# A change to a kernel

A Trainium2 kernel in Tile for eight cores. Each change is traced through the code before it is run; then its result is given, and at the end why.

## The inputs

From the reference program:

~~~python
D_MODEL = 2048
BATCH = 1
SEQ = 256
DEPTH = 1
CONV_CH = D_MODEL // 2
CONV_K = 31
HEAD_DIM = 128
HEADS_PER_GROUP = 4
DILATED_GROUPS = ((128, 1), (512, 4), (2048, 16))
N_GROUPS = len(DILATED_GROUPS)
N_ATTN_HEADS = HEADS_PER_GROUP * N_GROUPS
ATTN_WIDTH = N_ATTN_HEADS * HEAD_DIM
ATTN_OUT_WIDTH = HEADS_PER_GROUP * HEAD_DIM
BAND_BLOCK = 128
OFF_Q = 2 * CONV_CH
OFF_K = OFF_Q + ATTN_WIDTH
OFF_V = OFF_K + ATTN_WIDTH
OFF_G = OFF_V + ATTN_WIDTH
IN_COLS = OFF_G + 2 * D_MODEL
PEER_HEADS = 8
PEER_NKEYS = 128
PEER_EXPERTS = PEER_NKEYS * PEER_NKEYS
PEER_TOPK = 16
PEER_QDIM = 256
PEER_HALF = PEER_QDIM // 2
PEER_CHUNK = 128
EPS = 1e-6
kernel_name = "hybrid_conv_dilatedattn_peer_adaln"
_drawn_inputs = setup_float32
def setup_float32(seed: int = 0) -> dict:
    key = jax.random.key(0)
    ks = jax.random.split(key, 24)
    D, L = D_MODEL, DEPTH
    nrm = lambda k, shape, s: jax.random.normal(k, shape, jnp.float32) * s
    return {
        "x": nrm(ks[0], (BATCH, SEQ, D), 1.0),
        "c": nrm(ks[1], (BATCH, D), 1.0),
        "norm1_g": 1.0 + nrm(ks[2], (L, D), 0.02),
        "norm2_g": 1.0 + nrm(ks[3], (L, D), 0.02),
        "w_ada": nrm(ks[4], (L, D, 6 * D), 0.5 * D ** -0.5),
        "b_ada": nrm(ks[5], (L, 6 * D), 0.01),
        "w_in": nrm(ks[6], (L, D, IN_COLS), D ** -0.5),
        "conv_dw": nrm(ks[7], (L, CONV_K, CONV_CH), CONV_K ** -0.5),
        "conv_db": nrm(ks[8], (L, CONV_CH), 0.01),
        "conv_ln_g": 1.0 + nrm(ks[9], (L, CONV_CH), 0.02),
        "conv_ln_b": nrm(ks[10], (L, CONV_CH), 0.01),
        "w_conv_out": nrm(ks[11], (L, CONV_CH, D), CONV_CH ** -0.5),
        "b_conv_out": nrm(ks[12], (L, D), 0.01),
        "q_norm_g": 1.0 + nrm(ks[13], (L, N_ATTN_HEADS, HEAD_DIM), 0.02),
        "k_norm_g": 1.0 + nrm(ks[14], (L, N_ATTN_HEADS, HEAD_DIM), 0.02),
        "w_attn_o": nrm(ks[15], (L, ATTN_OUT_WIDTH, D), ATTN_OUT_WIDTH ** -0.5),
        "w_out": nrm(ks[16], (L, D, D), D ** -0.5),
        "peer_w_q": nrm(ks[17], (L, D, PEER_HEADS * PEER_QDIM), D ** -0.5),
        "peer_sub_keys": nrm(ks[18], (L, PEER_HEADS, 2, PEER_NKEYS, PEER_HALF), PEER_HALF ** -0.5),
        "peer_w_up": nrm(ks[19], (L, PEER_EXPERTS, D), D ** -0.5),
        "peer_w_down": nrm(ks[20], (L, PEER_EXPERTS, D), PEER_HEADS ** -0.5),
    }
def setup_float32(seed=0):
    import zlib
    import numpy as np
    out = dict(_drawn_inputs(seed))
    spreads = {}
    factors = {'norm1_g': 8.0,
     'norm2_g': 22.509,
     'b_ada': 6.273,
     'conv_db': 35.296,
     'conv_ln_g': 25.219,
     'conv_ln_b': 52.955,
     'b_conv_out': 37.258,
     'q_norm_g': 8.0,
     'k_norm_g': 8.0}
    for name, (base, spread) in spreads.items():
        noise = np.random.default_rng([zlib.crc32(name.encode()), seed]).standard_normal(out[name].shape)
        drawn = base * np.exp(spread * noise) if base else spread * noise
        out[name] = __import__('jax').numpy.asarray(drawn.astype(out[name].dtype))
    for name, factor in factors.items():
        out[name] = (out[name] * factor).astype(out[name].dtype)
    return out
def setup_inputs():
    return {k: jnp.asarray(v).astype(jnp.bfloat16) for k, v in setup_float32(0).items()}
~~~

## The kernel

This version passes the check below. Parts that the changes do not touch are left out, as marked.

~~~python
import contextlib
import concourse.bass as bass
from concourse import mybir
from concourse.masks import make_identity
G8 = [list(range(8))]
E8 = ("core_a", "core_b", "hbm")
F32 = mybir.dt.float32
F16 = mybir.dt.float16
BF = mybir.dt.bfloat16
I32 = mybir.dt.int32
U32 = mybir.dt.uint32
A = mybir.ActivationFunctionType
O = mybir.AluOpType
AX = mybir.AxisListType
EPS = 1e-6
DEPTH = 4
OFF_Q, OFF_K, OFF_V, OFF_G = 2048, 3584, 5120, 6656
def input_shard_spec():
    return {
        "norm2_g": (None, E8),
        "conv_dw": (None, None, E8),
        "conv_db": (None, E8),
# ... lines 23 to 32 left out
    }
def exchange(tc, items):
    with tc.collective(replica_groups=G8, shared_outs=[it[0] for it in items], sems=len(items)) as cc:
        incs = []
        for sem, (o, i, kind, pat) in zip(cc.sems, items):
            incs.append(cc.remote_dma_broadcast_einops(o, i, remote_sem=sem, **{kind: pat}))
        return [cc.wait_inc(sem, inc, acquire=[it[0]]) for sem, inc, it in zip(cc.sems, incs, items)]
def kernel(tc, ins, outs):
    nc = tc.nc
    ET = mybir.EngineType
    with tc.manual_schedule(engines={ET.PE, ET.DVE, ET.Activation, ET.SP}):
        _body(tc, ins, outs)
def _body(tc, ins, outs):
    nc = tc.nc
    V, S, P, T = nc.vector, nc.scalar, nc.gpsimd, nc.tensor
    flight, holds = [], []
    def behind(i, other, why):
        tc.add_manual_dep(i.ins, other.ins.name, mybir.DependencyInfo(mybir.DependencyClass.Sync, mybir.DependencyReason.DATA), reason=why)
    depth = [DEPTH]
    def load(out, in_):
        i = nc.sync.dma_start(out=out, in_=in_)
        if len(flight) >= depth[0]:
            behind(i, flight[-depth[0]], "load depth")
        while holds:
            behind(i, holds.pop(), "exchange first")
        flight.append(i)
    def rsqrt(o, x_, tmp, n):
        V.tensor_single_scalar(tmp[:, 0:n].bitcast(I32), x_.bitcast(I32), 1, op=O.arith_shift_right)
        V.tensor_scalar(o.bitcast(I32), tmp[:, 0:n].bitcast(I32), -1.0, 1597463007.0, op0=O.mult, op1=O.add)
        for _ in range(2):
            V.tensor_tensor(tmp[:, 0:n], o, o, op=O.mult)
            V.scalar_tensor_tensor(tmp[:, 0:n], tmp[:, 0:n], -0.5, x_, op0=O.mult, op1=O.mult)
            V.scalar_tensor_tensor(o, tmp[:, 0:n], 1.5, o, op0=O.add, op1=O.mult)
    out = outs[0]
    with contextlib.ExitStack() as es:
        cst = es.enter_context(tc.sbuf_pool(name="cst", bufs=1))
        big = es.enter_context(tc.sbuf_pool(name="big", bufs=1))
        upp = es.enter_context(tc.sbuf_pool(name="upp", bufs=1))
        act = es.enter_context(tc.sbuf_pool(name="act", bufs=1))
        sm = es.enter_context(tc.sbuf_pool(name="sm", bufs=1))
        ps = es.enter_context(tc.psum_pool(name="ps", bufs=1))
        K = 1024
        def pa(name, bufs=4):
            return ps.tile([128, 512], F32, name=name, tag="a", bufs=bufs)
        def ptr(name, dt=F16):
            return ps.tile([128, 1024], dt, name=name, tag="t", bufs=2)
        def pss(name, shape=(128, 512), dt=F32):
            return ps.tile(list(shape), dt, name=name, tag="s", bufs=2)
        cT = cst.tile([128, 16], BF, name="cT")
        nc.sync.dma_start(out=cT[:], in_=ins["c"][0].rearrange("(p j) -> p j", p=128))
        xv = ins["x"][0].rearrange("(a p) d -> p a d", p=128)
        x = act.tile([128, 2, 2048], BF, name="x", offset=0)
        for a_ in range(2):
            for h in range(2):
                nc.scalar.dma_start(out=x[:, a_, h * 1024:(h + 1) * 1024], in_=xv[:, a_, h * 1024:(h + 1) * 1024])
        vecB = cst.tile([34, 128], BF, name="vecB")
        nc.scalar.dma_start(out=vecB[0:31, :], in_=ins["conv_dw"][0])
        nc.scalar.dma_start(out=vecB[31:32, :], in_=ins["conv_db"][:, :])
        nc.scalar.dma_start(out=vecB[32:33, :], in_=ins["conv_ln_g"][:, :])
        nc.scalar.dma_start(out=vecB[33:34, :], in_=ins["conv_ln_b"][:, :])
        wada = ins["w_ada"][0].rearrange("(p j) n -> p j n", p=128)
        ada = [upp.tile([128, 16, 256], BF, name=f"ada{c}", offset=c * 8 * K) for c in range(5)]
        def load_ada(c):
            for h in range(4):
                load(ada[c][:, h * 4:h * 4 + 4], wada[:, h * 4:h * 4 + 4, bass.ds(pid * 256 + c * 2048, 256)])
        wao = big.tile([128, 4, 256], BF, name="wao", offset=60 * K)
        load(wao[:], ins["w_attn_o"][0].rearrange("(r p) n -> p r n", p=128))
        sdma = nc.sync.dma_start
        pid = nc.partition_id()
        vecA = cst.tile([16, 128], BF, name="vecA")
        sdma(out=vecA[:], in_=ins["norm1_g"][0].rearrange("(j p) -> j p", p=128))
        bad = cst.tile([6, 256], BF, name="bad")
        sdma(out=bad[:], in_=ins["b_ada"][0].rearrange("(ch f) -> ch f", ch=6)[:, bass.ds(pid * 256, 256)])
        load_ada(0)
        load_ada(1)
        unit = nc.snap(pid % 6) if hasattr(nc, "snap") else pid % 6
        par = pid % 2
        grp = unit // 2
        win = ins["w_in"][0].rearrange("(k p) n -> p k n", p=128)
        def load_w(dst, col, w=256, step=4):
            for h in range(0, 16, step):
                load(dst[:, h:h + step], win[:, h:h + step, bass.ds(col, w)])
        wg = big.tile([128, 2, 16, 128], BF, name="wg", offset=0)
        wqk = big.tile([128, 16, 512], BF, name="wqk", offset=8 * K)
        wv = big.tile([128, 16, 256], BF, name="wv", offset=24 * K)
        wgt = big.tile([128, 2, 16, 256], BF, name="wgt", offset=32 * K)
# ... lines 119 to 123 left out
        vecC = cst.tile([8, 128], BF, name="vecC")
        sdma(out=vecC[0:2, :], in_=ins["norm2_g"][0].rearrange("(j p) -> j p", p=128))
        sdma(out=vecC[2:4, :], in_=ins["b_conv_out"][0].rearrange("(j p) -> j p", p=128))
        sdma(out=vecC[4:6, :], in_=ins["q_norm_g"][0, bass.ds(unit * 2, 2), :])
        sdma(out=vecC[6:8, :], in_=ins["k_norm_g"][0, bass.ds(unit * 2, 2), :])
        skey = sm.tile([128, 2, 128], BF, name="skey")
        sdma(out=skey[:], in_=ins["peer_sub_keys"][0, 0].rearrange("a n e -> n a e"))
# ... lines 131 to 133 left out
        wco = big.tile([128, 8, 256], BF, name="wco", offset=56 * K)
        for h in range(2):
            load(wco[:, h * 4:h * 4 + 4], ins["w_conv_out"][0].rearrange("(r p) n -> p r n", p=128)[:, h * 4:h * 4 + 4])
        xo = sm.tile([128, 2, 256], BF, name="xo")
        sdma(out=xo[:], in_=xv[:, :, bass.ds(pid * 256, 256)])
# ... lines 139 to 141 left out
        id32 = cst.tile([128, 128], F32, name="id32")
        make_identity(nc, id32[:])
        iota = cst.tile([128, 128], F16, name="iota")
        P.iota(iota[:], pattern=[[1, 128]], base=0, channel_multiplier=0, allow_small_or_imprecise_dtypes=True)
        dist = act.tile([128, 512], I32, name="dist", offset=24 * K)
        P.iota(dist[:].rearrange("p (a b) -> p a b", a=2), pattern=[[128, 2], [-1, 256]], base=0, channel_multiplier=1)
        id16 = cst.tile([128, 128], F16, name="id16")
        V.tensor_copy(id16[:], id32[:])
        idb = cst.tile([128, 128], BF, name="idb")
        V.tensor_copy(idb[:], id32[:])
        ones = cst.tile([128, 128], F32, name="ones")
        V.memset(ones[:], 1.0)
        wrm = cst.tile([128, 512], BF, name="wrm")
        V.memset(wrm[:], 0.5)
        def warm(n, pool=pa):
            pw = pool("pw")
            for _ in range(n):
                T.matmul(pw[:], idb[:], wrm[:], start=True, stop=True)
        u = sm.tile([128, 286], F16, name="u")
        V.memset(u[:, 0:30], 0.0)
        th = sm.tile([128, 16], F32, name="th")
        S.activation(th[:], cT[:], A.Tanh, scale=0.5)
        sc_ = sm.tile([128, 16], F32, name="sc_")
        V.scalar_tensor_tensor(sc_[:], th[:], 1.0, cT[:], op0=O.add, op1=O.mult)
        sil = cst.tile([128, 16, 2], F16, name="sil")
        V.tensor_scalar(sil[:, :, 0], sc_[:], 0.5, None, op0=O.mult)
        V.scalar_tensor_tensor(sil[:, :, 1], sc_[:], 0.5, sil[:, :, 0], op0=O.mult, op1=O.subtract)
        xss = sm.tile([128, 2, 2], F32, name="xss")
        xn = act.tile([128, 2, 2048], F16, name="xn", offset=8 * K)
        xsc = act.tile([128, 2, 1024], F32, name="xsc", offset=16 * K)
        for a_ in range(2):
# ... lines 173 to 175 left out
        xr = sm.tile([128, 2], F32, name="xr")
        xs1 = sm.tile([128, 2], F32, name="xs1")
        rtmp = sm.tile([128, 8], F32, name="rtmp")
# ... lines 179 to 181 left out
        for a_ in range(2):
# ... lines 183 to 185 left out
        for ct in range(2):
            T.transpose(vpa[:, 64 + 6 * ct:70 + 6 * ct], bad[:, ct * 128:(ct + 1) * 128], idb[0:6, 0:6])
        vTA = cst.tile([128, 28], F32, name="vTA")
# ... lines 189 to 192 left out
        mod = cst.tile([128, 6, 2], F32, name="mod")
        def gemv(chs, name, between=None):
            n = len(chs)
            gp = pss(name)
# ... lines 197 to 213 left out
        vT = cst.tile([128, 42], F32, name="vT")
        V.tensor_copy(vT[:, 0:34], vps[:, 0:34])
        lnh = cst.tile([128, 2], F32, name="lnh")
        V.tensor_scalar(lnh[:], vT[:, 32:34], 0.5, None, op0=O.mult)
        dg = upp.tile([128, 31, 128], BF, name="dg", offset=48 * K)
        def taps(k0, k1):
            for k in range(k0, k1):
                V.tensor_scalar(dg[:, k, :], idb[:], vT[:, k:k + 1], 0.5, op0=O.mult, op1=O.mult)
        taps(0, 12)
        xT = []
        for q in range(4):
            pt = ps.tile([128, 4, 256], F16, name=f"xT{q}", tag="a", bufs=4)
# ... lines 226 to 230 left out
        m1r = sm.tile([128, 8, 4], F32, name="m1r")
        exchange(tc, [(m1r[:], mod[:, 0:2, :].rearrange("p a b -> p (a b)"), "repeat", "R p f -> S p R f")])
        a1 = sm.tile([128, 16], F32, name="a1")
# ... lines 234 to 236 left out
        hT = act.tile([128, 16, 256], F16, name="hT", offset=16 * K)
# ... lines 238 to 244 left out
        qss = sm.tile([128, 2, 4], F32, name="qss")
        qn = upp.tile([128, 2, 512], F16, name="qn", offset=56 * K)
        vv = sm.tile([128, 2, 256], F16, name="vv")
        sq_ = sm.tile([128, 2, 128], F32, name="sq_")
        qr = sm.tile([128, 2, 4], F32, name="qr")
        pqk = [pa("pqk0"), None]
        def qk(a_, n0, n1):
            for n in range(n0, n1):
                k = korder[n]
                T.matmul(pqk[a_][:], hT[:, k, a_ * 128:(a_ + 1) * 128], wqk[:, k, :], start=(n == 0), stop=(n == 15))
        def qksq(a_):
            for i in range(4):
                S.activation(sq_[:, i % 2, :], pqk[a_][:, i * 128:(i + 1) * 128], A.Square, accum_out=qss[:, a_, i:i + 1])
# ... lines 258 to 263 left out
        msk = act.tile([128, 3, 512], F32, name="msk", offset=26 * K)
        dtmp = act.tile([128, 512], I32, name="dtmp", offset=32 * K)
# ... lines 266 to 271 left out
        bias = upp.tile([128, 2, 256], F32, name="bias", offset=62 * K)
# ... lines 273 to 284 left out
        for i in range(2):
            for n, k in enumerate(korder):
                T.matmul(pg[:, i * 256:(i + 1) * 256], wg[:, i, k, :], hT[:, k, :], start=(n == 0), stop=(n == 15))
        pv = pa("pv")
        def vproj(a_):
            for k in range(16):
                T.matmul(pv[:, a_ * 256:(a_ + 1) * 256], hT[:, k, a_ * 128:(a_ + 1) * 128], wv[:, k, :], start=(k == 0), stop=(k == 15))
        tg = sm.tile([128, 256], F32, name="tg")
        S.activation(tg[:], pg[:, 256:512], A.Tanh, scale=0.5)
# ... lines 294 to 296 left out
        qkg = cst.tile([128, 2], F32, name="qkg")
        V.scalar_tensor_tensor(qkg[:], vT[:, 38:40], 128.0 ** -0.5, vT[:, 40:42], op0=O.mult, op1=O.mult)
        qkT = act.tile([128, 4, 256], F16, name="qkT", offset=32 * K)
        ptq = [ptr("ptq0"), ptr("ptq1")]
        for a_ in range(2):
            for i in range(4):
                T.transpose(ptq[i // 2][:, i % 2 * 256 + a_ * 128:i % 2 * 256 + (a_ + 1) * 128], qn[:, a_, i * 128:(i + 1) * 128], id16[:])
        vproj(0)
# ... lines 305 to 308 left out
        md = sm.tile([128, 8], F32, name="md")
        mdv = md[:].rearrange("p (a j t) -> p a j t", a=2, j=2)
        nm = sm.tile([128, 4], F32, name="nm")
        sb_ = act.tile([128, 4, 256], F32, name="sb_", offset=28 * K)
        pr = upp.tile([128, 4, 256], F16, name="pr", offset=58 * K)
        prT = upp.tile([128, 4, 256], F16, name="prT", offset=60 * K)
        def score(ix):
            a_, j = ix // 2, ix % 2
            p_ = pss(f"psc{ix}")
            T.matmul(p_[:, 0:256], qkT[:, j, a_ * 128:(a_ + 1) * 128], qkT[:, 2 + j, :], start=True, stop=True)
            V.tensor_tensor(sb_[:, ix, :], p_[:, 0:256], bias[:, a_, :], op=O.add)
            V.reduce_max(mdv[:, a_, j, 0:1], sb_[:, ix, :], axis=AX.X)
            V.tensor_scalar(nm[:, ix:ix + 1], mdv[:, a_, j, 0:1], -1.0, None, op0=O.mult)
            S.activation(pr[:, ix, :], sb_[:, ix, :], A.Exp, bias=nm[:, ix:ix + 1], accum_out=mdv[:, a_, j, 1:2])
        def probT(ix):
            a_ = ix // 2
            pt = ptr(f"ptp{ix}")
            for kk in range(a_ + 1):
                T.transpose(pt[:, kk * 128:(kk + 1) * 128], pr[:, ix, kk * 128:(kk + 1) * 128], id16[:])
            S.copy(prT[:, ix, 0:(a_ + 1) * 128], pt[:, 0:(a_ + 1) * 128])
        def attnv(ix):
            a_, j = ix // 2, ix % 2
            for kk in range(a_ + 1):
                T.matmul(po[:, ix * 128:(ix + 1) * 128], prT[:, ix, kk * 128:(kk + 1) * 128], vv[:, kk, j * 128:(j + 1) * 128],
                         start=(kk == 0), stop=(kk == a_))
        tgt = act.tile([128, 4, 256], F32, name="tgt", offset=24 * K)
        pgt = [pa("pgt0"), None]
        def gate(i, ct, k0=0, k1=16):
            for k in range(k0, k1):
                T.matmul(pgt[i][:, ct * 256:(ct + 1) * 256], wgt[:, i, k, ct * 128:(ct + 1) * 128], hT[:, k, :],
                         start=(k == 0), stop=(k == 15))
        pc = pa("pc")
        def conv(k0, k1):
            for k in range(k0, k1):
                T.matmul(pc[:, 0:256], dg[:, k, :], u[:, k:k + 256], start=(k == 0), stop=(k == 30))
        score(0)
        score(1)
        conv(0, 31)
        cv = big.tile([128, 2, 256], F32, name="cv", offset=0)
# ... lines 348 to 353 left out
        vproj(1)
        mdr = sm.tile([128, 8, 8], F32, name="mdr")
        exchange(tc, [(mdr[:], md[:], "repeat", "R p f -> S p R f")])
        pst = pss("pst", (1, 512))
        T.matmul(pst[:], ones[:, 0:1], cv[:].rearrange("p a b -> p (a b)"), start=True, stop=True)
        cst_s = big.tile([1, 512], F32, name="cst_s", offset=2 * K)
        V.tensor_copy(cst_s[:], pst[:])
        str_ = big.tile([8, 512], F32, name="str_", offset=4 * K)
        exchange(tc, [(str_[:], cst_s[:], "repeat", "R p f -> S (R p) f")])
        S.copy(vv[:].rearrange("p a b -> p (a b)"), pv[:])
        probT(2)
        probT(3)
        gate(0, 0)
        po = pa("po")
        for ix in range(4):
            attnv(ix)
        pls = pss("pls")
        for a_ in range(2):
            for t_ in range(2):
                T.matmul(pls[:, a_ * 2 + t_:a_ * 2 + t_ + 1], str_[:, t_ * 256 + a_ * 128:t_ * 256 + (a_ + 1) * 128], ones[0:8, 0:1],
                         start=True, stop=True)
        gate(0, 1)
        m6 = mdr[:, 0:6, :].rearrange("p (g b) (c t) -> p g b c t", b=2, t=2)
        M = sm.tile([128, 2, 4], F32, name="M")
        V.tensor_tensor(M[:], m6[:, 0, :, :, 0], m6[:, 1, :, :, 0], op=O.max)
        V.tensor_tensor(M[:], M[:], m6[:, 2, :, :, 0], op=O.max)
        ex = sm.tile([128, 3, 2, 4], F32, name="ex")
# ... lines 381 to 383 left out
        zs = sm.tile([128, 3, 2, 4], F32, name="zs")
        for g in range(3):
            V.tensor_tensor(zs[:, g], ex[:, g], m6[:, g, :, :, 1], op=O.mult)
        zz = sm.tile([128, 2, 4], F32, name="zz")
# ... lines 388 to 390 left out
        fo = sm.tile([128, 4], F32, name="fo")
        V.tensor_tensor(fo[:], ex[:].rearrange("p g b c -> p (g b) c")[:, bass.ds(unit, 1), :].rearrange("p a c -> p (a c)"),
                        zz[:, bass.ds(par, 1), :].rearrange("p a c -> p (a c)"), op=O.mult)
        st = sm.tile([128, 2, 2], F32, name="st")
        V.tensor_scalar(st[:].rearrange("p a b -> p (a b)"), pls[:, 0:4], 1.0 / 1024, None, op0=O.mult)
        m2 = sm.tile([128, 2], F32, name="m2")
# ... lines 397 to 399 left out
        lnr = sm.tile([128, 4], F32, name="lnr")
        rsqrt(lnr[:, 0:2], m2[:], rtmp, 2)
        V.tensor_tensor(lnr[:, 2:4], lnr[:, 0:2], st[:, :, 0], op=O.mult)
        of = sm.tile([128, 4, 128], F16, name="of")
# ... lines 404 to 412 left out
        oT = sm.tile([128, 512], F16, name="oT")
        S.copy(oT[:], pot[:, 0:512])
        orr = act.tile([128, 8, 512], F16, name="orr", offset=8 * K)
        exchange(tc, [(orr[:], oT[:], "repeat", "R p f -> S p R f")])
        S.activation(tgt[:, 0:2, :].rearrange("p a b -> p (a b)"), pgt[0][:], A.Tanh, scale=0.5)
        ln1 = big.tile([128, 256], F32, name="ln1", offset=6 * K)
# ... lines 419 to 421 left out
        ln2 = big.tile([128, 256], F32, name="ln2", offset=7 * K)
        S.activation(ln2[:], ln1[:], A.Tanh)
        uf = sm.tile([128, 256], F16, name="uf")
        V.scalar_tensor_tensor(uf[:], ln2[:], 1.0, ln1[:], op0=O.add, op1=O.mult)
        ur = act.tile([128, 8, 256], F16, name="ur", offset=0)
        arrived = exchange(tc, [(ur[:], uf[:], "repeat", "R p f -> S p R f")])
        pgt[1] = pa("pgt1")
        gate(1, 0)
        gate(1, 1)
        osum = sm.tile([128, 2, 512], F16, name="osum")
# ... lines 432 to 434 left out
        S.activation(tgt[:, 2:4, :].rearrange("p a b -> p (a b)"), pgt[1][:], A.Tanh, scale=0.5)
        wo = big.tile([128, 16, 256], BF, name="wo", offset=48 * K)
# ... lines 437 to 439 left out
        wq = sm.tile([128, 16, 256], BF, name="wq", tag="wq")
# ... lines 441 to 443 left out
        def load_up(q):
            off = (8, 16, 24, 32, 40, 0, 56, 48)[q] * K
            if q in PEQ:
                t = big.tile([128, 2, 2048], BF, name=f"upr{q}", offset=off)
                raw.append(t)
                for i in range(2):
                    for h in range(2):
                        e = q * 2 + i
                        load(t[:, i, h * 1024:(h + 1) * 1024], ins["peer_w_up"][0, e * 128:(e + 1) * 128, h * 1024:(h + 1) * 1024])
                return
            t = big.tile([128, 8, 512], BF, name=f"upr{q}", offset=off)
            raw.append(t)
            for b in range(4):
                load(t[b * 32:(b + 1) * 32], ins["peer_w_up"][0, q * 256:(q + 1) * 256, b * 512:(b + 1) * 512].rearrange("(g e) f -> e g f", g=8))
        upT = []
        PEQ = ()
        def up_turn():
            e = len(upT)
            if e // 2 in PEQ:
                t = upp.tile([128, 16, 128], BF, name=f"upT{e}", offset=e * 4 * K)
                for h in range(2):
                    pt = ptr(f"ptu{e}_{h}", BF)
                    for k in range(8):
                        T.transpose(pt[:, k * 128:(k + 1) * 128], raw[e // 2][:, e % 2, h * 8 + k:2048:16], idb[:])
                    S.copy(t[:, h * 8:h * 8 + 8, :].rearrange("p a b -> p (a b)"), pt[:])
                upT.append([t[:, k, :] for k in range(16)])
                return
            t = upp.tile([128, 8, 4, 32], I32, name=f"upT{e}", offset=e * 4 * K)
            src = raw[e // 2][:, (e % 2) * 4:(e % 2) * 4 + 4, :].rearrange("p g f -> p (g f)").bitcast(I32)
            V.transpose(t[:].rearrange("p c g e -> p g c e"), src.rearrange("p (g i c) -> p g c i", g=4, i=32))
            v = t[:].rearrange("p c g e -> p (c g e)").bitcast(BF).rearrange("p (c n s) -> p c s n", c=8, s=2)
            upT.append([v[:, k // 2, k % 2, :] for k in range(16)])
        mg = sm.tile([128, 2, 256], F16, name="mg")
        yc = act.tile([128, 512], F32, name="yc", offset=4 * K)
        ya = act.tile([128, 512], F32, name="ya", offset=6 * K)
        pya = pa("pya")
        for ct in range(2):
# ... lines 481 to 486 left out
        for ct in range(2):
# ... lines 488 to 493 left out
        mr = act.tile([128, 2, 8, 256], F16, name="mr", offset=16 * K)
        arrived = exchange(tc, [(mr[:, ct], mg[:, ct, :], "repeat", "R p f -> S p R f") for ct in range(2)])
# ... lines 496 to 499 left out
        modr = sm.tile([128, 2, 256], F32, name="modr")
        v2 = sm.tile([128, 2, 2], F32, name="v2")
        V.scalar_tensor_tensor(v2[:, 1], mod[:, 4, :], 1.0, vT[:, 34:36], op0=O.add, op1=O.mult)
        V.tensor_scalar(v2[:, 0], mod[:, 2, :], 0.5, None, op0=O.mult)
        vh = sm.tile([128, 2, 2, 2], F16, name="vh")
        V.tensor_copy(vh[:, 0], v2[:])
        V.tensor_tensor(vh[:, 1], v2[:], vh[:, 0], op=O.subtract)
        pmb = pss("pmb")
        for i in range(2):
            for ct in range(2):
                for l in range(2):
                    T.matmul(pmb[:, (i * 2 + ct) * 128:(i * 2 + ct + 1) * 128], vh[:, l, i, ct:ct + 1].to_broadcast([128, 128]), id16[:],
                             start=(l == 0), stop=(l == 1))
        S.copy(modr[:].rearrange("p a b -> p (a b)"), pmb[:])
        ptm = [pa("ptm0"), pa("ptm1")]
        x1 = sm.tile([128, 2, 256], F32, name="x1")
        xq = act.tile([128, 2, 256], F32, name="xq", offset=10 * K)
        xa = sm.tile([128, 2, 256], F16, name="xa")
        ss = sm.tile([128, 2], F32, name="ss")
        x1q = act.tile([128, 2, 256], F32, name="x1q", offset=6 * K)
        ga2 = act.tile([128, 256], F32, name="ga2", offset=28 * K)
        xoa = act.tile([128, 2, 256], F32, name="xoa", offset=29 * K)
        V.tensor_tensor(ga2[:], modr[:, 0, :], modr[:, 1, :], op=O.mult)
        V.tensor_tensor(xoa[:], xo[:], modr[:, 1, :].unsqueeze(1).to_broadcast([128, 2, 256]), op=O.mult)
        for a_ in range(2):
            for i, k in enumerate([0, 2, 4, 6, 8, 10, 12, 14, 1, 3, 5, 7, 9, 11, 13, 15]):
                T.matmul(ptm[a_][:, 0:256], mr[:, k % 2, k // 2, a_ * 128:(a_ + 1) * 128], wo[:, k, :], start=(i == 0), stop=(i == 15))
        psh = pss("psh")
        for ct in range(2):
            T.matmul(psh[0:1, ct * 128:(ct + 1) * 128], mod[:, 3, ct:ct + 1], id32[:], start=True, stop=True)
        shr = sm.tile([1, 256], F32, name="shr")
        S.copy(shr[:], psh[0:1, 0:256])
        ga2 = act.tile([128, 256], F32, name="ga2", offset=28 * K)
        xoa = act.tile([128, 2, 256], F32, name="xoa", offset=29 * K)
        V.tensor_tensor(ga2[:], modr[:, 0, :], modr[:, 1, :], op=O.mult)
        V.tensor_tensor(xoa[:], xo[:], modr[:, 1, :].unsqueeze(1).to_broadcast([128, 2, 256]), op=O.mult)
        xaT = act.tile([16, 2, 16, 128], F16, name="xaT", offset=8 * K)
        pxt = []
        def xa_half(a_):
            V.tensor_tensor(xq[:, a_, :], ptm[a_][:, 0:256], ga2[:], op=O.mult)
            V.tensor_tensor(xa[:, a_, :], xq[:, a_, :], xoa[:, a_, :], op=O.add)
            t = [ps.tile([128, 8, 128], F16, name=f"pxt{a_}{h}", tag="ta"[a_], bufs=(2, 4)[a_]) for h in range(2)]
            for k in range(16):
                T.transpose(t[k // 8][0:16, k % 8, :], xa[:, a_, k:256:16], id16[:])
            pxt.append(t)
        def x1_half(a_):
            V.tensor_tensor(x1[:, a_, :], ptm[a_][:, 0:256], modr[:, 0, :], op=O.mult)
            V.tensor_tensor(x1[:, a_, :], x1[:, a_, :], xo[:, a_, :], op=O.add)
            S.activation(x1q[:, a_, :], x1[:, a_, :], A.Square, accum_out=ss[:, a_:a_ + 1])
        def xaT_half(a_):
            V.tensor_copy(xaT[:, a_, 0:8, :], pxt[a_][0][0:16])
            S.copy(xaT[:, a_, 8:16, :], pxt[a_][1][0:16])
        xa_half(0)
        x1_half(0)
        xa_half(1)
        xaT_half(0)
        x1_half(1)
        xaT_half(1)
        for k in range(16):
            T.matmul(psh[0:16, 256 + k:257 + k], shr[:, k:256:16], ones[0:1, 0:1], start=True, stop=True)
        sh16 = sm.tile([16, 16], F16, name="sh16")
        S.copy(sh16[:], psh[0:16, 256:272])
        ssr = sm.tile([128, 8, 2], F32, name="ssr")
        sh2r = sm.tile([128, 16], F16, name="sh2r")
        xr2 = act.tile([128, 2, 16, 128], F16, name="xr2", offset=0)
        items = [(xr2[:, a_].rearrange("p k t -> p (k t)"), xaT[:, a_].rearrange("p k t -> p (k t)"), "repeat", "R p f -> S (R p) f")
                 for a_ in range(2)]
        items.insert(1, (ssr[:], ss[:], "repeat", "R p f -> S p R f"))
        arrived = exchange(tc, items + [(sh2r[:], sh16[:], "repeat", "R p f -> S (R p) f")])
        skT = cst.tile([128, 2, 128], BF, name="skT")
        skp = ptr("skp", BF)
        for a_ in range(2):
            T.transpose(skp[:, a_ * 128:(a_ + 1) * 128], skey[:, a_, :], idb[:])
        S.copy(skT[:].rearrange("p a b -> p (a b)"), skp[:, 0:256])
        warm(10)
        st2 = sm.tile([128, 2], F32, name="st2")
        V.reduce_sum(st2[:], ssr[:].rearrange("p r a -> p a r"), axis=AX.X)
        r2 = sm.tile([128, 2], F32, name="r2")
        V.tensor_scalar(st2[:], st2[:], 1.0 / 2048, EPS, op0=O.mult, op1=O.add)
        rsqrt(r2[:], st2[:], rtmp, 2)
        up_turn()
        pnb = pss("pnb")
        for a_ in range(2):
            T.matmul(pnb[:, a_ * 128:(a_ + 1) * 128], r2[:, a_:a_ + 1].to_broadcast([128, 128]), id32[:], start=True, stop=True)
        warm(6)
        rs = sm.tile([128, 256], F16, name="rs")
        V.tensor_copy(rs[:], pnb[:, 0:256])
        h2 = act.tile([128, 16, 258], F16, name="h2", offset=24 * K)
# ... lines 588 to 594 left out
        for _ in range(7):
            up_turn()
        x1h = sm.tile([128, 2, 256], F16, name="x1h")
        x1l = sm.tile([128, 2, 256], F16, name="x1l")
        qT = sm.tile([128, 2, 256], F16, name="qT")
        qb = sm.tile([128, 2], F32, name="qb")
# ... lines 601 to 609 left out
        sc = act.tile([128, 4, 128], F32, name="sc", offset=12 * K)
        psc = pa("pscore")
        for a_ in range(2):
# ... lines 613 to 616 left out
        ga = act.tile([128, 16, 256], F16, name="ga", offset=16 * K)
        ub = sm.tile([128, 16], F32, name="ub")
        def up(e):
            p_ = pa(f"pu{e}")
            for k in range(16):
                T.matmul(p_[:, 0:257], upT[e][k], h2[:, k, 0:257], start=(k == 0), stop=(k == 15))
            S.copy(ub[:, e:e + 1], p_[:, 256:257])
            S.activation(ga[:, e, :], p_[:, 0:256], A.Gelu, bias=ub[:, e:e + 1])
        ada.append(sm.tile([128, 16, 256], BF, name="ada5", tag="wq"))
        load_ada(5)
        sct = sm.tile([128, 2, 128], F32, name="sct")
        tv = sm.tile([128, 4, 16], F32, name="tv")
        ti = sm.tile([128, 4, 16], U32, name="ti")
# ... lines 630 to 642 left out
        up(2)
        up(3)
        tf = sm.tile([128, 4, 16], F16, name="tf")
        V.tensor_copy(tf[:], ti[:])
        lst = act.tile([16, 3, 256], F16, name="lst", offset=14 * K)
        cand = act.tile([128, 2, 16, 16], F32, name="cand", offset=8 * K)
        cdt = act.tile([128, 2, 256], F32, name="cdt", offset=10 * K)
        top = sm.tile([128, 2, 16], F32, name="top")
        ci = sm.tile([128, 2, 16], U32, name="ci")
        for a_ in range(2):
# ... lines 653 to 655 left out
        for a_ in range(2):
            V.max(top[:, a_, 0:8], cf[a_])
        for a_ in range(2):
            V.match_replace(out=cdt[:, a_], in_to_replace=top[:, a_, 0:8], in_values=cf[a_], imm_value=-3e38)
        for a_ in range(2):
            V.max(top[:, a_, 8:16], cdt[:, a_])
        ee = sm.tile([128, 2, 16], F32, name="ee")
        e2 = sm.tile([128, 2, 16], F32, name="e2")
        es_ = sm.tile([128, 2], F32, name="es_")
        V.tensor_tensor(ee[:], top[:], top[:, :, 0:1].to_broadcast([128, 2, 16]), op=O.subtract)
        S.activation(ee[:], ee[:], A.Tanh, scale=0.5)
        for a_ in range(2):
# ... lines 668 to 672 left out
        cij = sm.tile([128, 2, 2, 16], U32, name="cij")
        V.tensor_single_scalar(cij[:, 0], ci[:], 4, op=O.logical_shift_right)
        V.tensor_single_scalar(cij[:, 1], ci[:], 15, op=O.bitwise_and)
        cfl = sm.tile([128, 2, 32], F16, name="cfl")
        V.tensor_copy(cfl[:], cij[:].rearrange("p i a k -> p i (a k)"))
        oh = sm.tile([128, 2, 32, 16], F16, name="oh")
        ef = sm.tile([128, 2, 32], F32, name="ef")
# ... lines 680 to 682 left out
        pk = sm.tile([128, 3, 2, 16], F16, name="pk")
# ... lines 684 to 696 left out
        up(6)
# ... lines 698 to 702 left out
        lr = sm.tile([128, 3, 32], F16, name="lr")
        exchange(tc, [(lr[:], lst[:], "rearrange", "R k c (S t) -> S (R k) c t")])
        up_turn()
        up_turn()
        up(7)
        lrf = sm.tile([128, 3, 32], F32, name="lrf")
        V.tensor_copy(lrf[:], lr[:])
        oh1 = upp.tile([128, 32, 128], F16, name="oh1", offset=0)
        oh2 = upp.tile([128, 32, 128], F16, name="oh2", offset=8 * K)
        gs = upp.tile([128, 2, 8, 16, 16], F16, name="gs", offset=16 * K)
        gr = upp.tile([128, 2, 8, 16, 16], F16, name="gr", offset=24 * K)
        osq = sm.tile([128, 2, 4, 128], F16, name="osq")
        def onehots(q):
            for t in range(q * 4, q * 4 + 4):
                V.tensor_scalar(oh1[:, t, :], iota[:], lrf[:, 0, t:t + 1], lrf[:, 2, t:t + 1], op0=O.is_equal, op1=O.mult)
                if q in (0, 1, 2, 7):
                    S.activation(osq[:, q % 2, t % 4, :], iota[:], A.Square, scale=-1.0, bias=lrf[:, 1, t:t + 1])
                else:
                    (P if q in (3, 4, 5, 6) else V).tensor_scalar(oh2[:, t, :], iota[:], lrf[:, 1, t:t + 1], None, op0=O.is_equal)
            if q in (0, 1, 2, 7):
                S.activation(oh2[:, q * 4:q * 4 + 4, :].rearrange("p a b -> p (a b)"), osq[:, q % 2].rearrange("p a b -> p (a b)"),
                             A.Relu, scale=-1.0, bias=ones[:, 0:1])
        qorder = (0, 1, 3, 2, 4, 7, 5, 6)
        def outer(n):
            q = qorder[n]
            p_ = pss(f"pG{q}")
            for i in range(4):
                T.matmul(p_[:, i * 128:(i + 1) * 128], oh2[:, q * 4 + i, :], oh1[:, q * 4 + i, :], start=True, stop=True)
            dst = gs[:, q // 4, :, :, q % 4 * 4:q % 4 * 4 + 4].rearrange("p s n t -> p t (s n)")
            S.copy(dst, p_[:].rearrange("p (t n) -> p t n", t=4))
        def half(u):
            exchange(tc, [(gr[:, u].rearrange("p s n t -> p s (n t)"), gs[:, u].rearrange("p s n t -> p s (n t)"), "rearrange", "R P S F -> S P R F")])
        def weigh(u, e0, e1):
            v = ga[:, e0:e1, :].rearrange("p e (r u t) -> p u e r t", r=8, u=2)[:, u]
            V.tensor_tensor(v, v, gr[:, u, :, e0:e1, :].rearrange("p r e t -> p e r t"), op=O.mult)
# ... lines 738 to 767 left out
        for q in range(8):
            t = big.tile([128, 2, 2048], BF, name=f"wd{q}", offset=(8, 16, 24, 32, 40, 0, 56, 48)[q] * K)
# ... lines 770 to 775 left out
        def cols(c, ap):
            j0, n = chunks[c]
            return ap.rearrange("p (r j) -> p r j", j=32)[:, :, j0:j0 + n // 8]
        sp, rp, fr = [], [], []
        for c, (t0, n) in enumerate(chunks):
            o_ = (0, 4, 6)[c]
            sp.append(upp.tile([128, 2, 8, n], F16, name=f"sp{c}", offset=(32 + o_) * K))
            rp.append(upp.tile([128, 2, 8, n], F16, name=f"rp{c}", offset=(40 + o_) * K))
            fr.append(upp.tile([n, 8, 256], BF, name=f"fr{c}", offset=(48 + 4 * c) * K))
        def scatter(c, cts):
            exchange(tc, [(rp[c][:, ct], sp[c][:, ct], "rearrange", "R P S F -> S P R F") for ct in cts])
        idp = sm.tile([128, 128], F16, name="idp")
# ... lines 788 to 791 left out
        def begin(c):
            t0, n = chunks[c]
            pf[c] = pss(f"pf{c}")
            for l, v in enumerate((x1h, x1l)):
                for a_ in range(2):
                    T.matmul(pf[c][a_ * n // 2:(a_ + 1) * n // 2, 0:256], idp[:, (0, 64, 96)[c]:(0, 64, 96)[c] + n // 2], v[:, a_, :], start=(l == 0), stop=False, skip_group_check=True)
        def finish(c):
            t0, n = chunks[c]
            for ct in range(2):
                for r in range(8):
                    T.matmul(pf[c][0:n, ct * 128:(ct + 1) * 128], rp[c][:, ct, r, :], idg[:, ct, :], start=False, stop=(r == 7), skip_group_check=True)
            fs = sm.tile([n, 256], BF, name=f"fs{c}")
            V.tensor_copy(fs[:], pf[c][0:n, 0:256])
            exchange(tc, [(fr[c][:], fs[:], "repeat", "R p f -> S p R f")])
            nc.sync.dma_start(out=out[0].rearrange("(r j) d -> r j d", j=32)[:, t0:t0 + n // 8, :], in_=fr[c][:].rearrange("p r f -> p (r f)"))
        def evac(k, o_, i_):
            if k % 2:
                V.tensor_copy(o_, i_)
            else:
                S.copy(o_, i_)
        pd = [pa(f"pd0_{s}") for s in range(4)]
        for e in range(16):
# ... lines 814 to 823 left out
            if e == 7:
# ... lines 825 to 827 left out
                idg = sm.tile([128, 2, 128], F16, name="idg")
# ... lines 829 to 859 left out
~~~

## The check

Each version is built for the chip and then run in the instruction-level simulator with its race detector on. The run must end, and the outputs must be finite and agree with the reference within bounds. A version can fail by a data race, a semaphore race, a deadlock, NaN or inf, wrong values, a read of memory that it has not written, or a refusal by the build. The simulator fills memory that was never written with NaN and refuses most reads of bytes that still belong to an earlier tile. Tile gives a tile its slot at its first write; tiles of one tag take their slots in the order in which the code first writes them, while other ready work may be reordered; a deadlock over slots is found when the kernel is built.

## Change 1, to the kernel above

~~~diff
--- before.py
+++ after.py
@@ -78,33 +78,30 @@
             return ps.tile([128, 1024], dt, name=name, tag="t", bufs=2)
         def pss(name, shape=(128, 512), dt=F32):
             return ps.tile(list(shape), dt, name=name, tag="s", bufs=2)
-        cT = cst.tile([128, 16], BF, name="cT")
-        nc.sync.dma_start(out=cT[:], in_=ins["c"][0].rearrange("(p j) -> p j", p=128))
         xv = ins["x"][0].rearrange("(a p) d -> p a d", p=128)
         x = act.tile([128, 2, 2048], BF, name="x", offset=0)
-        for a_ in range(2):
-            for h in range(2):
-                nc.scalar.dma_start(out=x[:, a_, h * 1024:(h + 1) * 1024], in_=xv[:, a_, h * 1024:(h + 1) * 1024])
-        vecB = cst.tile([34, 128], BF, name="vecB")
-        nc.scalar.dma_start(out=vecB[0:31, :], in_=ins["conv_dw"][0])
-        nc.scalar.dma_start(out=vecB[31:32, :], in_=ins["conv_db"][:, :])
-        nc.scalar.dma_start(out=vecB[32:33, :], in_=ins["conv_ln_g"][:, :])
-        nc.scalar.dma_start(out=vecB[33:34, :], in_=ins["conv_ln_b"][:, :])
+        cT = cst.tile([128, 16], BF, name="cT")
+        nc.scalar.dma_start(out=cT[:], in_=ins["c"][0].rearrange("(p j) -> p j", p=128))
+        for a_ in range(2):
+            nc.scalar.dma_start(out=x[:, a_, :], in_=xv[:, a_, :])
         wada = ins["w_ada"][0].rearrange("(p j) n -> p j n", p=128)
         ada = [upp.tile([128, 16, 256], BF, name=f"ada{c}", offset=c * 8 * K) for c in range(5)]
         def load_ada(c):
             for h in range(4):
                 load(ada[c][:, h * 4:h * 4 + 4], wada[:, h * 4:h * 4 + 4, bass.ds(pid * 256 + c * 2048, 256)])
-        wao = big.tile([128, 4, 256], BF, name="wao", offset=60 * K)
-        load(wao[:], ins["w_attn_o"][0].rearrange("(r p) n -> p r n", p=128))
         sdma = nc.sync.dma_start
         pid = nc.partition_id()
+        load_ada(0)
         vecA = cst.tile([16, 128], BF, name="vecA")
         sdma(out=vecA[:], in_=ins["norm1_g"][0].rearrange("(j p) -> j p", p=128))
         bad = cst.tile([6, 256], BF, name="bad")
         sdma(out=bad[:], in_=ins["b_ada"][0].rearrange("(ch f) -> ch f", ch=6)[:, bass.ds(pid * 256, 256)])
-        load_ada(0)
         load_ada(1)
+        vecB = cst.tile([34, 128], BF, name="vecB")
+        sdma(out=vecB[0:31, :], in_=ins["conv_dw"][0])
+        sdma(out=vecB[31:32, :], in_=ins["conv_db"][:, :])
+        sdma(out=vecB[32:33, :], in_=ins["conv_ln_g"][:, :])
+        sdma(out=vecB[33:34, :], in_=ins["conv_ln_b"][:, :])
         unit = nc.snap(pid % 6) if hasattr(nc, "snap") else pid % 6
         par = pid % 2
         grp = unit // 2
@@ -131,6 +128,8 @@
         load_w(wv, unit * 256 + OFF_V)
         load_w(wgt[:, 0], pid * 256 + OFF_G)
         load_w(wgt[:, 1], pid * 256 + OFF_G + 2048)
+        wao = big.tile([128, 4, 256], BF, name="wao", offset=60 * K)
+        load(wao[:], ins["w_attn_o"][0].rearrange("(r p) n -> p r n", p=128))
         wco = big.tile([128, 8, 256], BF, name="wco", offset=56 * K)
         for h in range(2):
             load(wco[:, h * 4:h * 4 + 4], ins["w_conv_out"][0].rearrange("(r p) n -> p r n", p=128)[:, h * 4:h * 4 + 4])
@@ -286,8 +285,8 @@
             for n, k in enumerate(korder):
                 T.matmul(pg[:, i * 256:(i + 1) * 256], wg[:, i, k, :], hT[:, k, :], start=(n == 0), stop=(n == 15))
         pv = pa("pv")
-        def vproj(a_):
-            for k in range(16):
+        def vproj(a_, k0=0, k1=16):
+            for k in range(k0, k1):
                 T.matmul(pv[:, a_ * 256:(a_ + 1) * 256], hT[:, k, a_ * 128:(a_ + 1) * 128], wv[:, k, :], start=(k == 0), stop=(k == 15))
         tg = sm.tile([128, 256], F32, name="tg")
         S.activation(tg[:], pg[:, 256:512], A.Tanh, scale=0.5)
@@ -301,7 +300,7 @@
         for a_ in range(2):
             for i in range(4):
                 T.transpose(ptq[i // 2][:, i % 2 * 256 + a_ * 128:i % 2 * 256 + (a_ + 1) * 128], qn[:, a_, i * 128:(i + 1) * 128], id16[:])
-        vproj(0)
+        vproj(0, 0, 8)
         V.scalar_tensor_tensor(u[:, 30:286], tg[:], 1.0, pg[:, 0:256], op0=O.add, op1=O.mult)
         for i in range(2):
             V.tensor_scalar(qkT[:, i, :], ptq[0][:, i * 256:(i + 1) * 256], qkg[:, i:i + 1], None, op0=O.mult)
@@ -341,9 +340,10 @@
         def conv(k0, k1):
             for k in range(k0, k1):
                 T.matmul(pc[:, 0:256], dg[:, k, :], u[:, k:k + 256], start=(k == 0), stop=(k == 30))
+        conv(0, 6)
         score(0)
         score(1)
-        conv(0, 31)
+        conv(6, 31)
         cv = big.tile([128, 2, 256], F32, name="cv", offset=0)
         S.activation(cv[:, 0, :], pc[:, 0:256], A.Identity, bias=vT[:, 31:32])
         S.activation(cv[:, 1, :], pc[:, 0:256], A.Square, bias=vT[:, 31:32])
@@ -351,7 +351,7 @@
         score(3)
         probT(0)
         probT(1)
-        vproj(1)
+        vproj(0, 8, 16)
         mdr = sm.tile([128, 8, 8], F32, name="mdr")
         exchange(tc, [(mdr[:], md[:], "repeat", "R p f -> S p R f")])
         pst = pss("pst", (1, 512))
@@ -360,19 +360,19 @@
         V.tensor_copy(cst_s[:], pst[:])
         str_ = big.tile([8, 512], F32, name="str_", offset=4 * K)
         exchange(tc, [(str_[:], cst_s[:], "repeat", "R p f -> S (R p) f")])
-        S.copy(vv[:].rearrange("p a b -> p (a b)"), pv[:])
         probT(2)
         probT(3)
+        vproj(1)
+        S.copy(vv[:].rearrange("p a b -> p (a b)"), pv[:])
+        pls = pss("pls")
+        for a_ in range(2):
+            for t_ in range(2):
+                T.matmul(pls[:, a_ * 2 + t_:a_ * 2 + t_ + 1], str_[:, t_ * 256 + a_ * 128:t_ * 256 + (a_ + 1) * 128], ones[0:8, 0:1],
+                         start=True, stop=True)
         gate(0, 0)
         po = pa("po")
         for ix in range(4):
             attnv(ix)
-        pls = pss("pls")
-        for a_ in range(2):
-            for t_ in range(2):
-                T.matmul(pls[:, a_ * 2 + t_:a_ * 2 + t_ + 1], str_[:, t_ * 256 + a_ * 128:t_ * 256 + (a_ + 1) * 128], ones[0:8, 0:1],
-                         start=True, stop=True)
-        gate(0, 1)
         m6 = mdr[:, 0:6, :].rearrange("p (g b) (c t) -> p g b c t", b=2, t=2)
         M = sm.tile([128, 2, 4], F32, name="M")
         V.tensor_tensor(M[:], m6[:, 0, :, :, 0], m6[:, 1, :, :, 0], op=O.max)
@@ -413,8 +413,6 @@
         oT = sm.tile([128, 512], F16, name="oT")
         S.copy(oT[:], pot[:, 0:512])
         orr = act.tile([128, 8, 512], F16, name="orr", offset=8 * K)
-        exchange(tc, [(orr[:], oT[:], "repeat", "R p f -> S p R f")])
-        S.activation(tgt[:, 0:2, :].rearrange("p a b -> p (a b)"), pgt[0][:], A.Tanh, scale=0.5)
         ln1 = big.tile([128, 256], F32, name="ln1", offset=6 * K)
         V.tensor_tensor(ln1[:], cv[:, 0, :], plb[:, 0:256], op=O.mult)
         V.tensor_tensor(ln1[:], ln1[:], plb[:, 256:512], op=O.subtract)
@@ -424,7 +422,8 @@
         uf = sm.tile([128, 256], F16, name="uf")
         V.scalar_tensor_tensor(uf[:], ln2[:], 1.0, ln1[:], op0=O.add, op1=O.mult)
         ur = act.tile([128, 8, 256], F16, name="ur", offset=0)
-        arrived = exchange(tc, [(ur[:], uf[:], "repeat", "R p f -> S p R f")])
+        gate(0, 1)
+        arrived = exchange(tc, [(o_[:], i_[:], "repeat", "R p f -> S p R f") for o_, i_ in ((orr, oT), (ur, uf))])
         pgt[1] = pa("pgt1")
         gate(1, 0)
         gate(1, 1)
@@ -432,6 +431,7 @@
         o3 = orr[:, 0:6, :].rearrange("p (g b) f -> p g b f", b=2)
         V.tensor_tensor(osum[:], o3[:, 0], o3[:, 1], op=O.add)
         V.tensor_tensor(osum[:], osum[:], o3[:, 2], op=O.add)
+        S.activation(tgt[:, 0:2, :].rearrange("p a b -> p (a b)"), pgt[0][:], A.Tanh, scale=0.5)
         S.activation(tgt[:, 2:4, :].rearrange("p a b -> p (a b)"), pgt[1][:], A.Tanh, scale=0.5)
         wo = big.tile([128, 16, 256], BF, name="wo", offset=48 * K)
         for h in range(4):
@@ -504,6 +504,16 @@
         vh = sm.tile([128, 2, 2, 2], F16, name="vh")
         V.tensor_copy(vh[:, 0], v2[:])
         V.tensor_tensor(vh[:, 1], v2[:], vh[:, 0], op=O.subtract)
+        warm(2)
+        psh = pss("psh")
+        for ct in range(2):
+            T.matmul(psh[0:1, ct * 128:(ct + 1) * 128], mod[:, 3, ct:ct + 1], id32[:], start=True, stop=True)
+        shr = sm.tile([1, 256], F32, name="shr")
+        S.copy(shr[:], psh[0:1, 0:256])
+        ga2 = act.tile([128, 256], F32, name="ga2", offset=28 * K)
+        xoa = act.tile([128, 2, 256], F32, name="xoa", offset=29 * K)
+        V.tensor_tensor(ga2[:], modr[:, 0, :], modr[:, 1, :], op=O.mult)
+        V.tensor_tensor(xoa[:], xo[:], modr[:, 1, :].unsqueeze(1).to_broadcast([128, 2, 256]), op=O.mult)
         pmb = pss("pmb")
         for i in range(2):
             for ct in range(2):
@@ -511,6 +521,11 @@
                     T.matmul(pmb[:, (i * 2 + ct) * 128:(i * 2 + ct + 1) * 128], vh[:, l, i, ct:ct + 1].to_broadcast([128, 128]), id16[:],
                              start=(l == 0), stop=(l == 1))
         S.copy(modr[:].rearrange("p a b -> p (a b)"), pmb[:])
+        for k in range(16):
+            T.matmul(psh[0:16, 256 + k:257 + k], shr[:, k:256:16], ones[0:1, 0:1], start=True, stop=True)
+        sh16 = sm.tile([16, 16], F16, name="sh16")
+        S.copy(sh16[:], psh[0:16, 256:272])
+        warm(4)
         ptm = [pa("ptm0"), pa("ptm1")]
         x1 = sm.tile([128, 2, 256], F32, name="x1")
         xq = act.tile([128, 2, 256], F32, name="xq", offset=10 * K)
@@ -524,15 +539,6 @@
         for a_ in range(2):
             for i, k in enumerate([0, 2, 4, 6, 8, 10, 12, 14, 1, 3, 5, 7, 9, 11, 13, 15]):
                 T.matmul(ptm[a_][:, 0:256], mr[:, k % 2, k // 2, a_ * 128:(a_ + 1) * 128], wo[:, k, :], start=(i == 0), stop=(i == 15))
-        psh = pss("psh")
-        for ct in range(2):
-            T.matmul(psh[0:1, ct * 128:(ct + 1) * 128], mod[:, 3, ct:ct + 1], id32[:], start=True, stop=True)
-        shr = sm.tile([1, 256], F32, name="shr")
-        S.copy(shr[:], psh[0:1, 0:256])
-        ga2 = act.tile([128, 256], F32, name="ga2", offset=28 * K)
-        xoa = act.tile([128, 2, 256], F32, name="xoa", offset=29 * K)
-        V.tensor_tensor(ga2[:], modr[:, 0, :], modr[:, 1, :], op=O.mult)
-        V.tensor_tensor(xoa[:], xo[:], modr[:, 1, :].unsqueeze(1).to_broadcast([128, 2, 256]), op=O.mult)
         xaT = act.tile([16, 2, 16, 128], F16, name="xaT", offset=8 * K)
         pxt = []
         def xa_half(a_):
@@ -542,42 +548,38 @@
             for k in range(16):
                 T.transpose(t[k // 8][0:16, k % 8, :], xa[:, a_, k:256:16], id16[:])
             pxt.append(t)
-        def x1_half(a_):
+        def x1_half(a_, first=lambda: None):
             V.tensor_tensor(x1[:, a_, :], ptm[a_][:, 0:256], modr[:, 0, :], op=O.mult)
             V.tensor_tensor(x1[:, a_, :], x1[:, a_, :], xo[:, a_, :], op=O.add)
+            first()
             S.activation(x1q[:, a_, :], x1[:, a_, :], A.Square, accum_out=ss[:, a_:a_ + 1])
-        def xaT_half(a_):
-            V.tensor_copy(xaT[:, a_, 0:8, :], pxt[a_][0][0:16])
+        def xaT_act(a_):
             S.copy(xaT[:, a_, 8:16, :], pxt[a_][1][0:16])
         xa_half(0)
         x1_half(0)
         xa_half(1)
-        xaT_half(0)
-        x1_half(1)
-        xaT_half(1)
-        for k in range(16):
-            T.matmul(psh[0:16, 256 + k:257 + k], shr[:, k:256:16], ones[0:1, 0:1], start=True, stop=True)
-        sh16 = sm.tile([16, 16], F16, name="sh16")
-        S.copy(sh16[:], psh[0:16, 256:272])
+        x1_half(1, lambda: xaT_act(0))
+        for a_ in range(2):
+            V.tensor_copy(xaT[:, a_, 0:8, :], pxt[a_][0][0:16])
+        xaT_act(1)
         ssr = sm.tile([128, 8, 2], F32, name="ssr")
         sh2r = sm.tile([128, 16], F16, name="sh2r")
         xr2 = act.tile([128, 2, 16, 128], F16, name="xr2", offset=0)
         items = [(xr2[:, a_].rearrange("p k t -> p (k t)"), xaT[:, a_].rearrange("p k t -> p (k t)"), "repeat", "R p f -> S (R p) f")
                  for a_ in range(2)]
-        items.insert(1, (ssr[:], ss[:], "repeat", "R p f -> S p R f"))
-        arrived = exchange(tc, items + [(sh2r[:], sh16[:], "repeat", "R p f -> S (R p) f")])
+        arrived = exchange(tc, [(sh2r[:], sh16[:], "repeat", "R p f -> S (R p) f"), (ssr[:], ss[:], "repeat", "R p f -> S p R f")] + items)
         skT = cst.tile([128, 2, 128], BF, name="skT")
         skp = ptr("skp", BF)
         for a_ in range(2):
             T.transpose(skp[:, a_ * 128:(a_ + 1) * 128], skey[:, a_, :], idb[:])
         S.copy(skT[:].rearrange("p a b -> p (a b)"), skp[:, 0:256])
         warm(10)
+        up_turn()
         st2 = sm.tile([128, 2], F32, name="st2")
         V.reduce_sum(st2[:], ssr[:].rearrange("p r a -> p a r"), axis=AX.X)
         r2 = sm.tile([128, 2], F32, name="r2")
         V.tensor_scalar(st2[:], st2[:], 1.0 / 2048, EPS, op0=O.mult, op1=O.add)
         rsqrt(r2[:], st2[:], rtmp, 2)
-        up_turn()
         pnb = pss("pnb")
         for a_ in range(2):
             T.matmul(pnb[:, a_ * 128:(a_ + 1) * 128], r2[:, a_:a_ + 1].to_broadcast([128, 128]), id32[:], start=True, stop=True)
@@ -592,7 +594,7 @@
         holds.append(arrived[-1])
         for q in range(2, 8):
             load_up(q)
-        for _ in range(7):
+        for _ in range(4):
             up_turn()
         x1h = sm.tile([128, 2, 256], F16, name="x1h")
         x1l = sm.tile([128, 2, 256], F16, name="x1l")
@@ -642,6 +644,7 @@
         up(1)
         up(2)
         up(3)
+        up_turn()
         tf = sm.tile([128, 4, 16], F16, name="tf")
         V.tensor_copy(tf[:], ti[:])
         lst = act.tile([16, 3, 256], F16, name="lst", offset=14 * K)
@@ -694,7 +697,6 @@
         for i in range(2):
             V.reduce_sum(ef[:, i], oh[:, i], axis=AX.X)
         V.tensor_copy(pk[:, 0:2].rearrange("p i a k -> p i (a k)"), ef[:])
-        up(6)
         pl = ptr("pl")
         for i in range(3):
             for a_ in range(2):
@@ -703,8 +705,11 @@
         lr = sm.tile([128, 3, 32], F16, name="lr")
         exchange(tc, [(lr[:], lst[:], "rearrange", "R k c (S t) -> S (R k) c t")])
         up_turn()
+        up(6)
         up_turn()
         up(7)
+        up_turn()
+        up_turn()
         lrf = sm.tile([128, 3, 32], F32, name="lrf")
         V.tensor_copy(lrf[:], lr[:])
         oh1 = upp.tile([128, 32, 128], F16, name="oh1", offset=0)
~~~

### Trace

1. Diff hunks, in order.
 - Startup: `cT` moves to the scalar queue. `x` arrives in two loads instead of four. `vecB` moves to the sync queue, and `load_ada(0)` precedes `vecA`.
 - `wao` (big, 60K) loads after `wgt`.
 - `vproj` gains `k0, k1`. `vproj(0)` splits 0..7 and 8..15 (PSUM tag "a", tile `pv`).
 - `conv` splits 0..5 and 6..30 around two scores (tile `pc`).
 - `vproj(1)` and the copy to `vv` move after `probT(3)`. `pls` (tag "s") moves before `gate(0, 0)`, and `gate(0, 1)` moves down.
 - The `orr` and `ur` exchanges merge, with two semaphores. The Tanh of `pgt[0]` moves after `gate(1, 1)`.
 - `warm(2)`, `psh`, `shr`, `ga2` and `xoa` are added before `pmb`. The `psh` column turns, `sh16` and `warm(4)` follow the `modr` copy.
 - The second old `psh`/`ga2`/`xoa` block goes.
 - `xaT_half` becomes `xaT_act` plus DVE copies, and the late `sh16` block goes.
 - The four exchange items are reordered.
 - `up_turn` calls move, and `up(6)` moves.

2. Startup. `load_ada` reads `pid` when called, and the first call follows `pid = nc.partition_id()`. The `load(wao...)` call does not use `pid`. `x[:, a_, :]` for a_ = 0, 1 covers all 2 x 2048 columns. `vecB` rows 0:31, 31, 32 and 33 are all still loaded. In `load`, `flight[-depth[0]]` is indexed only once the list is at least that long, so a reordered list indexes safely. `wao` occupies 4*256*2 = 2 KiB at 60K. `wco` is 8*256*2 = 4 KiB at 56K and ends at 60K, so the two are disjoint.

3. `vproj` split. Does the split accumulation in `pv[:, 0:256]` lose its partial sum? k = 0 has `start=True`, k = 7 and 8 have `start=False`, k = 15 stops. The matmuls between the halves go to `pc`, the score tiles and the `ptr` tiles, which are other PSUM tiles and so other banks. `vproj(1)`, whose start clears the bits of the whole `pv` bank, now comes after k = 15 of the first group. The Trainium skill's PSUM page says such a clear touches bits, not data, so columns 0:256 survive. `S.copy(vv...)` follows `vproj(1)` and precedes the `attnv` calls that read `vv`.

4. `conv` split. k = 0 starts, k = 5 and 6 continue, k = 30 stops. The intervening `score(0)` and `score(1)` write `pss` tiles. `dg` and `u` are operands written earlier: `u[:, 30:286]` is written after `vproj(0, 0, 8)`, before `conv(0, 6)`. The sum is unchanged.

5. `pls` and `gate`. `pls` reads `str_`, whose exchange is issued just above. Its input `cst_s` depends on `pst`, already issued on PE, so a core waiting at `pls` has already issued what its peers need. No other "s" tile is first written between the old and new position in the printed lines (`probT` uses "t", `po` uses "a"). `gate(0, 1)` starts a second group in `pgt[0]` after `gate(0, 0)` stopped; its columns 256:512 are disjoint from 0:256.

6. Does keeping `pgt[0]` until after `gate(1, 1)` jam tag "a" with four slots? In the printed lines, `pv` is released after the `vv` copy and `pc` after the two `cv` activations, both issued before `gate(1, 0)`. That leaves room for `pgt1`. The two Tanh instructions need only PE results issued earlier. Lines 404 to 412 are left out, so `plb` and `pot` cannot be placed in a pool; the printed lines show no cycle.

7. Merged exchange. `oT` is written by `S.copy(oT[:], pot[:, 0:512])` and `uf` by the DVE instruction above it. The comprehension yields (orr, oT) and (ur, uf). `exchange` gives one semaphore per item and waits on each with its own `acquire`. `osum` reads `orr` afterwards. Nothing collides.

8. The block before `pmb`. The order in the new code is:
 `modr = sm.tile([128, 2, 256], F32, name="modr")`, then `v2`, `vh`, `warm(2)`, `psh`, `shr`, then
 `V.tensor_tensor(ga2[:], modr[:, 0, :], modr[:, 1, :], op=O.mult)`
 `V.tensor_tensor(xoa[:], xo[:], modr[:, 1, :].unsqueeze(1)...)`, then the `pmb` matmuls, then
 `S.copy(modr[:].rearrange("p a b -> p (a b)"), pmb[:])`.
 Who writes `modr` before `ga2`? Between its creation and the `ga2` line, every instruction is printed: the writes go to `v2`, `vh`, the warm tile, `psh` and `shr`. None goes to `modr`.

9. Could an earlier, unseen writer supply the bytes? The `sm.tile(..., name="modr")` call makes the tile only here, after left-out lines 496 to 499, so no line above can write this object. It has its own tag by name in pool `sm`. Could scheduling place the copy first? A dependency is taken from the access order in the code, so the later `S.copy` is a write after these reads. Nothing makes them wait for it. Both DVE reads therefore take all 2 x 256 fp32 words of each partition while no write of the tile has been made.

10. Does the later recomputation mend it? The first old pair, after `x1q`, stays: hunk `-511` ends at `xq` and hunk `-524` begins at the `ptm` matmuls, so the lines creating `ga2` and `xoa` again after the copy are kept. Those overwrite 28K to 31K of `act` with right values, and `xa_half` uses the second objects. The final numbers might thus be right, but the early reads still execute. The check fails such a DVE read of memory that the version has not written, whatever becomes of the result. In the old code both pairs stood after `S.copy(modr...)`.

11. `psh` itself. `mod[:, 3]` was read before within the same section, and no printed line between the positions writes `mod`. `psh` and `pmb` take the two "s" slots together. `shr` is copied out before the later `start=True` matmuls to columns 256..271, and `sh16` is copied after k = 15. The `warm` tiles have no reader. No fault is added here.

12. `x1`/`xaT`. `xa_half(0)` and `xa_half(1)` fill `pxt` before `xaT_act(0)`, `xaT_act(1)` and the DVE copies read it. Both halves 0:8 and 8:16 of `xaT` are written for both a_ before the exchange. In the exchange, `sh16` and `ss` are written earlier, and four items pair with four semaphores; `arrived[-1]` is now the second `xr2` wait.

13. `up_turn` count on the printed lines: old 1 + 7 + 2 = 10; new 1 + 4 + 1 + 1 + 1 + 2 = 10. After the batch of four, e reaches 5, so `upT[0..4]` exist for `up(0)` to `up(3)`. The next turn gives `upT[5]`. Counting the printed turns alone, the turn before `up(6)` makes `upT[6]`, the one before `up(7)` makes `upT[7]`, and the last two make 8 and 9. The `up(4)` and `up(5)` calls are not printed, but both tiles exist after `up(3)`. `upT8` and `upT9` lie at 32K to 40K, clear of `oh1`, `oh2`, `gs` and `gr`, which end at 32K.

14. Weighing. The split groups, moved loads, exchanges and turns close on the printed lines. The one fault is certain on every schedule and data set: the added `ga2` and `xoa` instructions read `modr` ahead of its only writer. The nature of this access is a read of never-written memory. The forecast is a failure on that read.

Verdict before the run: it reads memory that it has not written, or goes out of bounds (chance of passing: 4 in 100).

### Result

The version read memory that it had not written, or went out of bounds.

~~~text
concourse.bass_interp.WorkerFailure: Worker process crashed during simulation: 1 (exit code 1), 2 (exit code 1), 3 (exit code 1), 4 (exit code 1), 5 (exit code 1), 6 (exit code 1), 7 (exit code 1), 8 (exit code 1)
Worker 1 raised RuntimeError: Attempt to read data for sbuf tensor modr_1039 (id: 95) accessed memory that's uninitialized
(The other workers' errors are in this exception's `raised`, and on stderr.)
~~~

## Trying a fix

Step 8 found this fault: `modr_1039` in the message is the tile `modr`, which the early `ga2` and `xoa` instructions read before `S.copy(modr...)`. Only that early pair needs to go, because step 10's retained pair already follows the copy and feeds `xa_half`.

~~~diff
--- before.py
+++ after.py
@@ -511,8 +511,4 @@
         shr = sm.tile([1, 256], F32, name="shr")
         S.copy(shr[:], psh[0:1, 0:256])
-        ga2 = act.tile([128, 256], F32, name="ga2", offset=28 * K)
-        xoa = act.tile([128, 2, 256], F32, name="xoa", offset=29 * K)
-        V.tensor_tensor(ga2[:], modr[:, 0, :], modr[:, 1, :], op=O.mult)
-        V.tensor_tensor(xoa[:], xo[:], modr[:, 1, :].unsqueeze(1).to_broadcast([128, 2, 256]), op=O.mult)
         pmb = pss("pmb")
         for i in range(2):
~~~

Every printed read of `modr` now follows its copy from `pmb`, and one `ga2`/`xoa` pair remains. The patch adds no tile; `psh` and `pmb` fill the two "s" slots and both are read out. The remaining risk is a fault that this early stop hid, in the moved loads, the merged exchange or the ten printed `up_turn` calls, where left-out lines may matter. The printed lines show none, so a pass is likely. Chance of passing: 88 in 100.

The patched version passed the check.

The run confirms that without the early pair the version passes the whole check, with the moved loads, merged exchange and `up_turn` order kept; it was not run on a chip. The patch cures the fault and adds no order. It gives up only the early, extra computation of `ga2` and `xoa`, whose results nothing read; the retained pair still stands before the `ptm` matmuls.

## Why change 1 failed

The deciding rule is the check's own: no DVE product may read memory that the version has not written. Dependencies follow code order, so a write that stands later in the code orders itself behind the read and cannot supply its bytes. Before the change, both `ga2`/`xoa` pairs stood behind `S.copy(modr...)`, which protected them.

On a chip the early reads would take stale SBUF, but both results are overwritten at 28K and 29K by the retained pair before `xa_half` reads them, so only the checker objects (not run).

The trace in hindsight. The forecast was right, by the real cause. Steps 8 and 9 decided it, and step 10 saw that the retained pair would make the final values good. Step 9 is false in one detail, that both instructions read the whole tile: the `ga2` product alone reads all 2 x 256 words of `modr`, and the `xoa` product only the second 256. Recounted: `ga2` takes 1 KiB at 28K and `xoa` 2 KiB at 29K, ending at 31K; the printed turns number ten before and after; `upT8` and `upT9` fill 32K to 40K. Step 6 left `plb` and `pot` open, and step 13 the calls of `up(4)` and `up(5)`. The patched version keeps these reordered lines, so its pass settles those doubts for the simulator.

To carry over. When a block is moved up or copied ahead, check each operand for a writer above the new place, even when a kept later copy recomputes the same result and makes the final values right.
